# A change to a kernel

A Trainium2 kernel in Tile. Each change is traced through the code before it is run; then its result is given, and at the end why.

## The inputs

From the reference program:

~~~python
D_MODEL = 1024
BATCH = 1
SEQ = 512
DEPTH = 1
CTX_LEN = 256
GRID_W = 64
EPS = 1e-6
MIX_WIDTH = D_MODEL
GLA_WIDTH = MIX_WIDTH // 2
DIFF_WIDTH = MIX_WIDTH - GLA_WIDTH
GLA_HEADS = 4
GLA_DV = GLA_WIDTH // GLA_HEADS
GLA_DK = GLA_DV // 2
GLA_QK = GLA_HEADS * GLA_DK
GLA_GATE_RANK = 16
GLA_GATE_NORM = 16.0
GLA_CHUNK = 64
DIFF_HEADS = 4
DIFF_DV = DIFF_WIDTH // DIFF_HEADS
DIFF_DH = DIFF_DV // 2
ROPE_BASE = 10000.0
ROPE_AXIS_DIM = DIFF_DH // 2
Q_BLOCK = 128
FFN_HIDDEN = ((8 * D_MODEL // 3 + 255) // 256) * 256
IN_SIZES = (GLA_QK, GLA_QK, GLA_WIDTH, GLA_WIDTH, 2 * GLA_GATE_RANK, DIFF_WIDTH, DIFF_WIDTH, DIFF_WIDTH)
W_IN_COLS = sum(IN_SIZES)
CHUNK = 64
D_FF = 2816
A_HEADS = 8
A_HEAD_DIM = 64
A_Q_W = A_HEADS * A_HEAD_DIM
IDX_HEADS = 8
IDX_DIM = 64
TOPK_MAX = 256
B_HEADS = 8
QK_NOPE = 64
QK_ROPE = 32
V_DIM = 64
Q_LORA = 384
KV_LORA = 256
B_V_W = B_HEADS * V_DIM
ROPE_THETA = 10000.0
NUM_BUCKETS = 32
MAX_DISTANCE = 128
IN_COLS = sum(IN_SIZES_2)
def setup_inputs(seed=0):
    out = dict(first_inputs(seed))
    for name, value in second_inputs(seed + 1).items():
        if name != "x":
            out[name + "_2"] = value
    return out
def setup_inputs(seed=0):
    import zlib
    import numpy as np
    out = dict(_drawn_inputs(seed))
    spreads = {}
    factors = {'b_mod': 3.929,
     'norm1_g': 8.0,
     'gla_gate_bias': 8.0,
     'gla_norm_g': 8.0,
     'diff_q_norm_g': 8.0,
     'diff_k_norm_g': 8.0,
     'diff_lambda_q': 8.0,
     'diff_lambda_k': 8.0,
     'diff_norm_g': 36.022,
     'norm2_g': 8.0,
     'b_ada_2': 4.072,
     'g_ffn1_2': 8.0,
     'g_mix_2': 7.828,
     'g_cq_2': 8.0,
     'w_uq_2': 3.414,
     'g_ckv_2': 8.0,
     'w_uk_2': 3.861,
     'rel_bias_2': 20.722,
     'g_ffn2_2': 7.447}
    for name, (base, spread) in spreads.items():
        noise = np.random.default_rng([zlib.crc32(name.encode()), seed]).standard_normal(out[name].shape)
        drawn = base * np.exp(spread * noise) if base else spread * noise
        out[name] = __import__('jax').numpy.asarray(drawn.astype(out[name].dtype))
    for name, factor in factors.items():
        out[name] = (out[name] * factor).astype(out[name].dtype)
    return out
~~~

## The kernel

This version passes the check below. Parts that the changes do not touch are left out, as marked.

~~~python
from contextlib import ExitStack
from itertools import islice
import numpy as np
import concourse.bass as bass
import concourse.tile as tile
from concourse import mybir
from concourse._compat import with_exitstack
F32 = mybir.dt.float32
F32R = mybir.dt.float32r
BF16 = mybir.dt.bfloat16
I32 = mybir.dt.int32
U8 = mybir.dt.uint8
AF = mybir.ActivationFunctionType
ALU = mybir.AluOpType
AX = mybir.AxisListType
NT = 512
NCX = 256
KD = 8
EPS = 1e-6
BIG = 1.0e30
TAKEN = -3.0e38
LEVELS = (64, 32, 16, 8, 4, 2, 1)
GROUPS = ((0, 5), (5, 5), (10, 5), (15, 7))
NHID = 22
NA, NE, ND = 14, 4, 20
PG, PB, PC = 2, 4, 2
def _bucket_steps():
    n_at = list(range(0, 8)) + [8, 12, 16, 23, 32, 46, 64, 91]
    order, steps = [15], [-float(1 << 30)]
    for b in range(14, -1, -1):
        order.append(b)
        steps.append(-(n_at[b + 1] - 1.0))
    for b in range(1, 16):
        order.append(16 + b)
        steps.append(float(n_at[b]))
    return order, steps
def _constants():
    p = np.arange(128)
    cols = {}
# ... lines 40 to 74 left out
_CONST_A = ("ident", "perm", "dmask", "freq", "steps", "q4mask")
def _feat(v):
    v = np.asarray(v)
    v = v.reshape(v.shape[:-1] + (v.shape[-1] // 128, 128))
    return np.moveaxis(v, -1, 0)
def _rows(w, kt):
    w = np.asarray(w)
    m = w.shape[1] // 128
    return np.ascontiguousarray(w.reshape(kt, 128, m, 128).transpose(2, 1, 0, 3)).reshape(m, 128, kt * 128)
def _modw(w):
    w = np.asarray(w)
    n = w.shape[1] // 1024
    return np.ascontiguousarray(w.reshape(8, 128, n, 8, 4, 32).transpose(2, 0, 1, 4, 3, 5)).reshape(n, 8, 128, 1024)
_SMALLS = (
# ... lines 89 to 92 left out
def pack(inp):
# ... lines 94 to 111 left out
    order, _ = _bucket_steps()
# ... lines 113 to 118 left out
    sm["rb"] = np.tile(rb, (4, 1))
    sm["rb_prev"] = np.tile(rp, (4, 1))
# ... lines 121 to 135 left out
    out["w_gd"] = np.ascontiguousarray(np.tile(gd.reshape(8, 128, 32).transpose(1, 0, 2), (1, 1, 4))).reshape(128, 1024)
    def tokw(v, per):
        kt, n = v.shape[0] // 128, v.shape[1]
        return np.ascontiguousarray(v.reshape(kt // per, per, 128, n).transpose(0, 2, 1, 3)).reshape(kt // per, 128, per * n)
# ... lines 140 to 146 left out
    out["w_out"] = _rows(g["w_out"][0], 8)
    def ffn(a, b, name):
        t = _rows(a, 8)
        out[name + "_in"] = np.ascontiguousarray(t.reshape(2, NHID, 128, 1024).transpose(1, 2, 0, 3)).reshape(NHID, 128, 2048)
        for i, (k0, n) in enumerate(GROUPS):
            out[f"{name}_out{i}"] = _rows(b[k0 * 128:(k0 + n) * 128], n)
# ... lines 153 to 170 left out
def kernel_body(ctx: ExitStack, tc: tile.TileContext, A: dict, out: bass.AP, dbg=None):
    nc = tc.nc
    V, SC, PE, GP = nc.vector, nc.scalar, nc.tensor, nc.gpsimd
    const = ctx.enter_context(tc.tile_pool(name="const", bufs=1))
    sp = ctx.enter_context(tc.tile_pool(name="s", bufs=1))
    sq_p = ctx.enter_context(tc.tile_pool(name="sq", bufs=5))
    wr = ctx.enter_context(tc.tile_pool(name="wr", bufs=3))
    wh = ctx.enter_context(tc.tile_pool(name="wh", bufs=8))
    wl = ctx.enter_context(tc.tile_pool(name="wl", bufs=8))
    dram = ctx.enter_context(tc.tile_pool(name="dram", bufs=1, space=bass.MemoryType.DRAM))
    tiny = ctx.enter_context(tc.tile_pool(name="tiny", bufs=10))
    ps_p = ctx.enter_context(tc.tile_pool(name="ps", bufs=1, space=bass.MemoryType.PSUM))
    def S(name, dt=F32):
        return sp.tile([128, 1024], dt, tag="a", name=name, bufs=NA)
    def E(name, dt=F32):
        return sp.tile([128, 1024], dt, tag="e", name=name, bufs=NE)
    def D(name, dt=F32):
        return sp.tile([128, 1024], dt, tag="d", name=name, bufs=ND)
    def SQ(name):
        return sq_p.tile([128, 256], F32, tag="sq", name=name)
    def T(name, n=4, dt=F32):
        t = tiny.tile([128, 16], dt, tag="t", name=name)
        return t[:, :n]
    def M(name, n=8):
        t = tiny.tile([128, 16], F32, tag="m", name=name, bufs=8)
        return t[:, :n]
    def G(name="g"):
        return ps_p.tile([128, 512], F32, tag="g", name=name, bufs=PG)
    def B(name="a"):
        return ps_p.tile([128, 512], F32, tag="b", name=name, bufs=PB)
    def C(name="c"):
        return ps_p.tile([128, 512], F32, tag="c", name=name, bufs=PC)
    def see(name, ap):
        if dbg is not None and name in dbg:
            nc.sync.dma_start(out=dbg[name], in_=ap)
    c3 = const.tile([128, 24], F32, name="c3")
    nc.scalar.dma_start(out=c3, in_=A["c3"])
    widths = {"ident": 128, "perm": 128, "dmask": 32, "freq": 16, "steps": 1, "q4mask": 32}
    ca = const.tile([128, sum(widths.values())], F32, name="ca")
# ... lines 210 to 215 left out
    smalls = const.tile([128, sum(w for _, w in _SMALLS)], F32, name="smalls")
# ... lines 217 to 222 left out
    def x_tiles(src, queue):
        xs[:] = [D(f"x{i}") for i in range(4)]
        for i in range(4):
            queue.dma_start(out=xs[i], in_=src[:, 2 * i:2 * i + 2, :])
    def xk(k):
        return xs[k // 2][:, (k % 2) * 512:(k % 2) * 512 + 512]
# ... lines 229 to 232 left out
    ones = const.tile([128, 128], F32, name="ones")
    V.memset(ones, 1.0)
    csil = const.tile([128, 24], F32, name="csil")
    SC.activation(csil, c3, AF.Silu)
    modx = const.tile([128, 48], F32, name="modx")
    modc = const.tile([128, 16], F32, name="modc")
    mod2 = const.tile([128, 72], F32, name="mod2")
    def mod_raw(src):
        raw = wr.tile([128, 1024], F32, tag="raw", name="raw")
        nc.sync.dma_start(out=raw, in_=src)
        return raw
    def mod_close(ps, dst, bias):
        t = SQ("modt")
        q8 = lambda a: a.rearrange("p (q r) -> p q r", r=32)
        V.tensor_tensor(q8(t), q8(ps), cs["dmask"].unsqueeze(1).to_broadcast([128, 8, 32]), op=ALU.mult)
        r = T("modr", 8)
        V.tensor_reduce(r, q8(t), axis=AX.X, op=ALU.add)
        V.tensor_tensor(dst, r, bias, op=ALU.add)
    def mod_mm(p, lhsT, src, first, last):
        for g in range(4):
            PE.matmul(p[32 * g:32 * g + 32, :256], lhsT=lhsT, rhs=src[:, 256 * g:256 * g + 256],
                      start=first, stop=last, tile_position=(0, 32 * g))
    def mod_vec(src, ci, dst, bias, pool=False):
        acc = D("macc")
        for k in range(KD):
            raw = mod_raw(src[k])
            c = csil[:, ci * 8 + k:ci * 8 + k + 1]
            if pool:
                SC.activation(raw if k else acc, raw, AF.Copy, scale=c)
                if k:
                    GP.tensor_tensor(acc, acc, raw, op=ALU.add)
            elif k == 0:
                V.tensor_scalar(acc, raw, c, None, op0=ALU.mult)
# ... lines 266 to 271 left out
    class Pieces:
        def __init__(self, tiles, width):
            self.tiles, self.width = tiles, width
        def __getitem__(self, key):
            i = key[1].start // self.width
            o = i * self.width
            return self.tiles[i][:, key[1].start - o:key[1].stop - o]
    def split_w(raw, n, eng=None):
        hi = wh.tile([128, 512], F32R, tag="hi", name="hi")
        lo = wl.tile([128, 512], F32R, tag="lo", name="lo")
        SC.copy(hi[:, :n], raw)
        (eng or V).tensor_tensor(lo[:, :n], raw, hi[:, :n].bitcast(F32), op=ALU.subtract)
        return hi, lo
    def load_w(src, n, eng=None, width=512):
        raw = wr.tile([128, 1024], F32, tag="raw", name="raw")
        nc.sync.dma_start(out=raw[:, :n], in_=src)
        ts = [split_w(raw[:, o:min(o + width, n)], min(width, n - o), eng) for o in range(0, n, width)]
        return tuple(Pieces(t, width) for t in zip(*ts))
    def mm3(ps, whi, wlo, xh, xl, first, last):
        PE.matmul(ps, lhsT=whi, rhs=xh, start=first, stop=False)
        PE.matmul(ps, lhsT=whi, rhs=xl, start=False, stop=False)
        PE.matmul(ps, lhsT=wlo, rhs=xh, start=False, stop=last)
    def mul(w, kt, ps, f, ks=None):
        hi, lo = w
        for k in ks or range(kt):
            c = slice(k * 128, k * 128 + 128)
            xh, xl = f(k)
            mm3(ps, hi[:, c], lo[:, c], xh, xl, k == 0, k == kt - 1)
    def half(f, hf):
        return lambda k: tuple(a[:, hf * 256:hf * 256 + 256] for a in f(k))
    def proj(src, kt, jobs, eng=None):
        w = load_w(src, kt * 128, eng)
        for ps, f in jobs:
            mul(w, kt, ps, f)
    def proj_halves(srcs, kt, outs, f):
        ws = [load_w(s, kt * 128) for s in srcs]
        for hf in range(2):
            for k in range(kt):
                c = slice(k * 128, k * 128 + 128)
                xh, xl = f(hf)(k)
                for (hi, lo), ps in zip(ws, outs):
                    mm3(ps[:, hf * 256:hf * 256 + 256], hi[:, c], lo[:, c], xh, xl, k == 0, k == kt - 1)
    def proj_tok(src, kt, per, n, toks):
        us = [load_w(src[u], per * n) for u in range(kt // per)]
        for f, evac in toks:
            ps = G("ptok")
            for k in range(kt):
                xh, xl = f(k)
                hi, lo = us[k // per]
                c = slice((k % per) * n, (k % per) * n + n)
                PE.matmul(ps[:, :n], lhsT=xh, rhs=hi[:, c], start=k == 0, stop=False)
                PE.matmul(ps[:, :n], lhsT=xh, rhs=lo[:, c], start=False, stop=False)
                PE.matmul(ps[:, :n], lhsT=xl, rhs=hi[:, c], start=False, stop=k == kt - 1)
            evac(ps[:, :n])
            yield
    def emit(*gens):
        for g in gens:
            for _ in g:
                pass
    def chain(*gens):
        for g in gens:
            yield from g
    def step(g, n):
        for _ in islice(g, n):
            pass
    def pipeline(units, fill=None, n=0):
        live, units = [], iter(units)
        while True:
            for u in list(live):
                if next(u, StopIteration) is StopIteration:
                    live.remove(u)
            u = next(units, None)
            if u is not None:
                next(u)
                live.append(u)
            elif not live:
                return
            if fill is not None:
                step(fill, n)
    def split(dst_hi, dst_lo, src):
        SC.copy(dst_hi, src)
        V.tensor_tensor(dst_lo, src, dst_hi.bitcast(F32), op=ALU.subtract)
    def rsq(v, n):
        y, t = T("rsy", n), T("rst", n)
        V.tensor_scalar(y.bitcast(I32), v.bitcast(I32), -0.5, 1597463007.0, op0=ALU.mult, op1=ALU.add)
        for _ in range(3):
            V.scalar_tensor_tensor(t, y, -0.5, y, op0=ALU.mult, op1=ALU.mult)
            V.tensor_tensor(t, t, v, op=ALU.mult)
            V.scalar_tensor_tensor(y, t, 1.5, y, op0=ALU.add, op1=ALU.mult)
        return y
# ... lines 362 to 382 left out
    def modulated(ks, src, r, gs, sh, dst):
        for k in ks:
            hi, lo, *t = dst(k)
            t = t[0] if t else SQ("mt")
            V.scalar_tensor_tensor(t, src(k), gs[:, k:k + 1], r, op0=ALU.mult, op1=ALU.mult)
            SC.activation(hi, t, AF.Identity, bias=sh[:, k:k + 1])
            V.scalar_tensor_tensor(lo, t, sh[:, k:k + 1], hi.bitcast(F32), op0=ALU.add, op1=ALU.subtract)
    def gains(g, scale, name):
        t = const.tile([128, 8], F32, name=name)
        V.scalar_tensor_tensor(t, scale, 1.0, g, op0=ALU.add, op1=ALU.mult)
        return t
    def pair(t):
        return t[:, 0:512], t[:, 512:1024]
    def xh_(hf):
        return lambda k: xk(k)[:, hf * 256:hf * 256 + 256]
    def norm_x(g, scale, sh, name):
        h, gs = [], []
        def go(hf):
            if not h:
                gs.append(gains(g, scale, name))
                h.extend(D(f"h{k}", F32R) for k in range(KD))
            r = norm_factor(xh_(hf), f"r{hf}")
            modulated(range(KD), xh_(hf), r, gs[0], sh, half(lambda k: pair(h[k]), hf))
        return (lambda k: pair(h[k])), go
    def add_out(ps, m, gate, hf=None):
        x = xk(m) if hf is None else xh_(hf)(m)
        V.scalar_tensor_tensor(x, ps, gate[:, m:m + 1], x, op0=ALU.mult, op1=ALU.add)
    def out_gemm(srcs, kt, f2, gate, after, halves=False, fill=0, last=None):
        if not halves:
            ms = range(4 if after is not None else KD)
            two = [(load_w(srcs[m], kt * 128), G("dn")) for m in range(2)]
            for ks in (range(kt - 1), range(kt - 1, kt)):
                for w, ps in two:
                    mul(w, kt, ps, f2(None), ks)
            for m in ms:
                if m < 2:
                    ps = two[m][1]
                else:
                    ps, w = G("dn"), load_w(srcs[m], kt * 128)
                    if m == KD - 1 and last is not None:
                        last()
                    mul(w, kt, ps, f2(None))
                add_out(ps, m, gate)
                for _ in range(fill):
                    bg()
        else:
            ws = [load_w(srcs[m], kt * 128) for m in range(4)]
            pss = [B("dn") for _ in range(4)]
            for hf in range(2):
                for m in range(4):
                    mul(ws[m], kt, pss[m][:, hf * 256:hf * 256 + 256], f2(hf))
            for m in range(4):
                add_out(pss[m], m, gate)
        if after is not None:
            ms = range(4, KD)
            ws = [load_w(srcs[m], kt * 128) for m in ms]
            for hf in range(2):
                for m, w in zip(ms, ws):
                    ps = B("dn")
                    mul(w, kt, ps[:, :256], f2(hf))
                    add_out(ps[:, :256], m, gate, hf)
                after(hf)
    def by_half(f):
        return lambda hf: f if hf is None else half(f, hf)
    background = []
    def bg():
        while background:
            try:
                next(background[0])
                return
            except StopIteration:
                background.pop(0)
    def norm_f(g, scale, sh, name):
        N, tt, misc_ = {}, {}, []
        def go(hf):
            if not misc_:
                misc_.append(gains(g, scale, name))
                dsh = const.tile([128, 4], F32, name=name + "d")
                V.tensor_tensor(dsh, sh[:, 4:8], sh[:, 0:4], op=ALU.subtract)
                misc_.append(dsh)
            for kh in range(2):
                tt[kh, hf] = S(f"tt{kh}{hf}")
                N[kh, hf] = [D(f"hq{kh}{hf}", F32R) for _ in range(2)]
            r = norm_factor(xh_(hf), f"r{hf}")
            def dst(k):
                c = slice((k % 4) * 256, (k % 4) * 256 + 256)
                hi, lo = N[k // 4, hf]
                return hi[:, c], lo[:, c], tt[k // 4, hf][:, c]
            modulated(range(KD), xh_(hf), r, misc_[0], sh, dst)
        def combine():
            dsh = misc_[1]
            c = lambda j: slice(j * 256, j * 256 + 256)
            t11, t12, t21, t22 = tt[0, 0], tt[0, 1], tt[1, 0], tt[1, 1]
            def done(key, t):
                hi, lo = N[key] = [S("hs", F32R) for _ in range(2)]
                split(hi, lo, t)
            V.tensor_tensor(t11, t12, t11, op=ALU.subtract)
            done("s1", t11)
            for j in range(4):
                V.scalar_tensor_tensor(t12[:, c(j)], t22[:, c(j)], dsh[:, j:j + 1], t12[:, c(j)], op0=ALU.add, op1=ALU.subtract)
            for j in range(4):
                V.scalar_tensor_tensor(t22[:, c(j)], t22[:, c(j)], sh[:, 4 + j:5 + j], t11[:, c(j)], op0=ALU.add, op1=ALU.subtract)
            done("s2", t22)
            done("s3", t12)
            for j in range(4):
                V.scalar_tensor_tensor(t21[:, c(j)], t21[:, c(j)], sh[:, 4 + j:5 + j], t22[:, c(j)], op0=ALU.add, op1=ALU.subtract)
            done("s4", t21)
        def f(hf):
            def at_(k):
                c = slice((k % 4) * 256, (k % 4) * 256 + 256)
                return tuple(a[:, c] for a in N[k // 4, hf])
            return at_
        return (N, f, combine), go
    def ffn(name, h, gate, after):
        N, f, combine = h
        src = lambda i, x: A[name + "_in"][i][:, x * 1024:x * 1024 + 1024]
        def prep(i):
            a, b, n = S("wga"), S("wup"), S("wsum")
            nc.sync.dma_start(out=b, in_=src(i, 1))
            nc.sync.dma_start(out=a, in_=src(i, 0))
            q0, q1 = slice(0, 512), slice(512, 1024)
            GP.tensor_tensor(n[:, q0], b[:, q0], b[:, q1], op=ALU.add)
            GP.tensor_tensor(n[:, q1], n[:, q0], a[:, q0], op=ALU.subtract)
            GP.tensor_tensor(b[:, q0], a[:, q0], b[:, q0], op=ALU.subtract)
            w = {x: split_w(t, 512) for x, t in (("a11", a[:, q0]), ("a12", a[:, q1]))}
            GP.tensor_tensor(a[:, q0], a[:, q1], n[:, q1], op=ALU.subtract)
            for x, t in (("s1", n[:, q0]), ("s2", n[:, q1]), ("s3", b[:, q0]), ("s4", a[:, q0]), ("a22", b[:, q1])):
                w[x] = split_w(t, 512)
            return w
        def part(ps, w, key):
            (hi, lo), (xh, xl) = w, N[key]
            for k in range(4):
                cw, cx = slice(k * 128, k * 128 + 128), slice(k * 256, k * 256 + 256)
                mm3(ps, hi[:, cw], lo[:, cw], xh[:, cx], xl[:, cx], k == 0, k == 3)
        def seven(w):
            X, Y, W, Z = G("p15"), B("p24"), G("p63"), B("p7")
            ps = [t[:, o:o + 256] for t, o in ((X, 0), (Y, 0), (X, 256), (W, 0), (Z, 0), (W, 256), (Y, 256))]
            u = E("u")
            c11, c12, c21, c22 = (u[:, j * 256:j * 256 + 256] for j in range(4))
            add = lambda o, x, y: V.tensor_tensor(o, x, y, op=ALU.add)
            part(ps[0], w["a11"], (0, 0))
            SC.copy(c21, ps[0])
            part(ps[1], w["a12"], (1, 0))
            add(c11, c21, ps[1])
            SC.activation(c11, c11, AF.Silu)
            part(ps[2], w["s1"], "s1")
            part(ps[3], w["s2"], "s2")
            add(c21, c21, ps[3])
            add(c12, c21, ps[2])
            part(ps[4], w["s3"], "s3")
            add(c22, c12, ps[4])
            add(c21, c21, ps[4])
            part(ps[5], w["s4"], (1, 1))
            add(c12, c12, ps[5])
            SC.activation(c12, c12, AF.Silu)
            part(ps[6], w["a22"], "s4")
            add(c21, c21, ps[6])
            return close(u, u[:, 0:512], u[:, 512:1024])
        def close(u, g_, up):
            V.tensor_tensor(u[:, 0:512], g_, up, op=ALU.mult)
            hd = D("hid", F32R)
            split(hd[:, 0:512], hd[:, 512:1024], u[:, 0:512])
            return hd
        ps = [(G("gate"), B("up")) for _ in range(2)]
        proj_halves([src(i, x) for i in range(2) for x in range(2)], KD, [p for q in ps for p in q], f)
        ws = {2: prep(2)}
        combine()
        hid, gi = [], 0
        for pgt, pup in ps:
            u = E("u")
            SC.activation(u[:, 0:512], pgt, AF.Silu)
            hid.append(close(u, u[:, 0:512], pup))
        for i in range(2, NHID):
            hid.append(seven(ws.pop(i)))
            k0, n = GROUPS[gi]
            more = lambda: ws.__setitem__(i + 1, prep(i + 1))
            if i + 1 < k0 + n:
                more()
            if i > 4:
                bg()
            if i + 1 == k0 + n:
                out_gemm(A[f"{name}_out{gi}"], n, by_half(lambda k: pair(hid[k])), gate, after if i + 1 == NHID else None,
                         fill=1, last=more)
                hid, gi = [], gi + 1
    gs_c = const.tile([128, 8], F32, name="gs_c")
    gs_1 = const.tile([128, 8], F32, name="gs_1")
    hx = [D(f"hx{k}", F32R) for k in range(KD)]
    hcp = [D(f"hc{k}", F32R) for k in range(4)]
    hx_k = lambda k: pair(hx[k])
    def hc_k(k):
        b = (k % 2) * 512
        return hcp[k // 2][:, b:b + 256], hcp[k // 2][:, b + 256:b + 512]
    ctx_k = lambda k: cT[k // 4][:, (k % 4) * 256:(k % 4) * 256 + 256]
    fsb = []
    for src in (ctx_k, xh_(0), xh_(1)):
        t = SQ("fac")
        V.tensor_copy(t, norm_factor(src, "r"))
        fsb.append(t)
    for hq in range(2):
        pm = G("modp")
        for k in range(KD):
            raw = mod_raw(A["w_mod0"][hq, k])
            for g in range(4):
                PE.matmul(pm[32 * g:32 * g + 2, 0:256], lhsT=csil[:, k:16:8], rhs=raw[:, g * 256:g * 256 + 256],
                          start=k == 0, stop=k == KD - 1, tile_position=(0, 32 * g))
        row = S("mrow")
        for g in range(4):
            (SC.copy if g % 2 else V.tensor_copy)(row[0:2, g * 256:g * 256 + 256], pm[32 * g:32 * g + 2, 0:256])
        pt = B("mrT")
        for i in range(8):
            PE.transpose(pt[:, 2 * i:2 * i + 2], row[0:2, i * 128:i * 128 + 128], ident[0:2, 0:2])
        q4 = slice(hq * 4, hq * 4 + 4)
        v2 = lambda t: t.rearrange("p (v q) -> p v q", q=8)[:, :, q4]
        p4 = pt[:, 0:16].rearrange("p (v q c) -> p c v q", v=2, c=2)
        for ci, m in ((1, modc), (0, modx[:, 0:16])):
            V.tensor_tensor(v2(m[:, 0:16]), p4[:, ci], v2(sm["b_mod"][:, 0:16]), op=ALU.add)
        for gs, m in ((gs_c, modc), (gs_1, modx)):
            V.scalar_tensor_tensor(gs[:, q4], m[:, 8 + hq * 4:12 + hq * 4], 1.0, sm["norm1_g"][:, q4], op0=ALU.add, op1=ALU.mult)
        ks = range(hq * 4, hq * 4 + 4)
        modulated(ks, ctx_k, fsb[0], gs_c, modc, hc_k)
        for hf in range(2):
            modulated(ks, xh_(hf), fsb[1 + hf], gs_1, modx, half(hx_k, hf))
# ... lines 605 to 611 left out
    mul(w, KD, psx, hx_k)
    SC.copy(gdn[:, 512:768], psc[:, :NCX])
    SC.copy(gdn[:, 0:512], psx)
    seg = S("seg")
    nc.scalar.dma_start(out=seg[:, 0:512], in_=A["const_seg"])
    V.memset(seg[:, 512:768], 1.0)
    nbias = const.tile([128, 4], F32, name="nbias")
# ... lines 619 to 630 left out
        V.tensor_scalar(t, u, 30.0, None, op0=ALU.min)
# ... lines 632 to 634 left out
        SC.activation(t, t, AF.Ln, bias=1.0)
    for t, u in zip(ga, gu):
        V.tensor_tensor(u, u, t, op=ALU.max)
    cf, eb, cec = S("cf"), S("eb"), S("cec")
    tb = const.tile([128, 8], F32, name="tb")
# ... lines 640 to 646 left out
    V.tensor_copy(tb, c4(eb)[:, :, 127])
    V.tensor_tensor(eb, eb, gu[1], op=ALU.subtract)
    V.tensor_tensor(cec[:, 512:1024], cec[:, 512:1024], gu[2][:, 512:1024], op=ALU.subtract)
    see("cf", cf)
    see("eb", eb)
    gq, gk, gkc = S("gq"), S("gk"), S("gkc")
    for m in range(2):
        ps, pc = G(), G()
        proj(A["w_fm"][m], KD, [(pc[:, :NCX], hc_k), (ps, hx_k)])
        SC.copy(gkc[:, m * 256:m * 256 + 256], pc[:, :NCX])
        SC.copy(gk[:, m * 512:m * 512 + 512], ps)
    for m in range(2):
        ps = G()
        proj(A["w_fm"][2 + m], KD, [(ps, hx_k)])
        SC.activation(gq[:, m * 512:m * 512 + 512], ps, AF.Copy, scale=0.125)
    def tok_k(t):
        if t < 2:
            return lambda k: tuple(a[:, t * 128:t * 128 + 128] for a in hc_k(k))
        return lambda k: tuple(a[:, (t - 2) * 128:(t - 2) * 128 + 128] for a in hx_k(k))
    def tok_store(dst):
        def put(t):
            return lambda ps: SC.copy(dst[t // 2][:, (t % 2) * 512:(t % 2) * 512 + 512], ps)
        return [(tok_k(t), put(t)) for t in range(6)]
    gv = [S(f"gv{i}") for i in range(3)]
# ... lines 671 to 673 left out
    dec = const.tile([128, 16], F32, name="dec")
# ... lines 675 to 677 left out
    def state(srcs, prev, a, dst):
# ... lines 679 to 681 left out
        for k_ap, _ in srcs:
            for p in range(2):
                PE.transpose(ps[:, i * 128:i * 128 + 128], k_ap(p), ident)
                i += 1
        SC.copy(kk[:, :i * 128], ps[:, :i * 128])
        ps = B("st")
        for p in range(2):
# ... lines 689 to 691 left out
        for p in range(2):
            for e in range(2):
                r = slice(64 * e, 64 * e + 64)
                s_ap = ps[r, p * 256 + e * 128:p * 256 + e * 128 + 128]
                d_ap = dst[r, p * 128:p * 128 + 128]
                if prev is None:
                    SC.copy(d_ap, s_ap)
                else:
                    V.scalar_tensor_tensor(d_ap, prev[r, p * 128:p * 128 + 128], a(p)[r], s_ap, op0=ALU.mult, op1=ALU.add)
    def states():
# ... lines 702 to 717 left out
        kx = [S("kf"), S("kb")]
        V.tensor_tensor(c4(kx[0]), cl_b, c4(cf), op=ALU.subtract)
        SC.activation(kx[0], kx[0], AF.Exp, scale=-1.0 / 16)
        SC.activation(kx[1], eb, AF.Exp, scale=-1.0 / 16)
# ... lines 722 to 731 left out
    lev = const.tile([128, 896], U8, name="lev")
# ... lines 733 to 736 left out
    def block(e, cp, i):
        j, p = divmod(i, 2)
        ch = 2 * cp + j
        return slice(64 * e, 64 * e + 64), slice(p * 512 + ch * 128, p * 512 + ch * 128 + 128), (p, ch)
    def level(li, h):
        if h:
# ... lines 743 to 746 left out
            em = d4(eb)[:, :, 1, 0:1].to_broadcast([128, nb, h])
            V.tensor_tensor(d4(qq)[:, :, 1, :], d4(cf)[:, :, 1, :], cm, op=ALU.subtract)
            V.tensor_tensor(d4(qq)[:, :, 0, :], em, d4(eb)[:, :, 0, :], op=ALU.subtract)
            GP.tensor_tensor(d4(kk)[:, :, 0, :], cm, d4(cf)[:, :, 0, :], op=ALU.subtract)
            GP.tensor_tensor(d4(kk)[:, :, 1, :], d4(eb)[:, :, 1, :], em, op=ALU.subtract)
            SC.activation(qq, qq, AF.Exp, scale=-1.0 / 16)
            SC.activation(kk, kk, AF.Exp, scale=-1.0 / 16)
# ... lines 754 to 757 left out
        for cp in range(2):
# ... lines 759 to 763 left out
            for e in range(2):
                d = at[cp][:, e * 512:e * 512 + 512]
                if li == 0:
                    SC.copy(d, ps[e])
                else:
                    m = lev[:, (li - 1) * 128:li * 128]
# ... lines 770 to 774 left out
    def levels():
        for li, h in enumerate(LEVELS + (0,)):
            level(li, h)
            yield
    ogn = []
    def outputs():
        qf, qb = S("gqf"), S("gqb")
        SC.activation(qf, cf, AF.Exp, scale=-1.0 / 16)
        V.tensor_tensor(qf, qf, gq, op=ALU.mult)
        V.tensor_tensor(c4(qb), tb_b, c4(eb), op=ALU.subtract)
        SC.activation(qb, qb, AF.Exp, scale=-1.0 / 16)
        V.tensor_tensor(qb, qb, gq, op=ALU.mult)
        yield
        ogn.extend(S(f"ogn{i}") for i in range(2))
        for cp in range(2):
            pss = [B("go") for _ in range(2)]
            for i in range(4):
                for z, q in enumerate((qf, qb, None)):
                    for e in range(2):
                        r, q_c, (p, ch) = block(e, cp, i)
                        d = pss[e][:, i * 128:i * 128 + 128]
                        if q is not None:
                            PE.matmul(d, lhsT=q[r, q_c], rhs=st[z][r, ch * 256 + p * 128:ch * 256 + p * 128 + 128],
                                      start=z == 0, stop=False)
# ... lines 799 to 810 left out
    dng = const.tile([128, 2], F32, name="dng")
# ... lines 812 to 817 left out
    lam = const.tile([128, 4], F32, name="lam")
# ... lines 819 to 854 left out
        GP.tensor_tensor(g8(a2), g8(a), y.unsqueeze(2).to_broadcast([128, 8, 64]), op=ALU.mult)
        return a2
    def flip(a):
        pt = B("dnT")
        for hd in range(4):
            PE.transpose(pt[:, hd * 128:hd * 128 + 128], a[:, hd * 128:hd * 128 + 128], ident)
        return pt
    rows = lambda c: (slice(64 * c, 64 * c + 64), slice(64 - 64 * c, 128 - 64 * c))
    K2 = [{}, {}]
    def put_k(t):
        def go(ps):
            pt = flip(normed(ps, 1, t, 1.0))
            i = 2 if t < 2 else (t - 2) // 2
            for c in range(2):
                r = rows(c)[0]
                if t % 2 == 0:
                    K2[c][i] = D(f"k2{c}{i}", F32R)
                d = K2[c][i].rearrange("p (h k) -> p h k", h=4)[:, :, (t % 2) * 128:(t % 2) * 128 + 128]
                SC.copy(d[0:64], c4(pt[r]))
                V.tensor_tensor(d[64:128], c4(pt[r]), d[0:64].bitcast(F32), op=ALU.subtract)
        return go
    qn_t = lambda qt: qn[qt // 2][:, (qt % 2) * 512:(qt % 2) * 512 + 512]
    def put_q(t):
        def go(ps):
            if t % 2 == 0:
                qn.append(D("qn"))
            normed(ps, 0, t, 0.125, qn_t(t - 2))
        return go
    def stack_q(qt):
        pt = flip(qn_t(qt))
        Q = [S(f"q2{c}", F32R) for c in range(2)]
        for c in range(2):
            r = rows(c)[0]
            SC.copy(Q[c][0:64, 0:512], pt[r])
            SC.copy(Q[c][64:128, 0:512], pt[r])
            V.tensor_tensor(Q[c][0:64, 512:1024], pt[r], Q[c][0:64, 0:512].bitcast(F32), op=ALU.subtract)
        return Q
    dv = [D(f"dv{i}") for i in range(3)]
# ... lines 893 to 895 left out
    def gr_proj():
        gr.extend(S(f"gr{i}") for i in range(2))
        for m in range(4):
            ps = G()
            proj(A["w_fm"][4 + m], KD, [(ps, hx_k)])
            SC.copy(gr[m // 2][:, (m % 2) * 512:(m % 2) * 512 + 512], ps)
            yield
    def mod_1(v, pool=False):
        return mod_vec(A["w_mod"][v], 0, modx[:, 16 + 8 * v:24 + 8 * v], sm["b_mod"][:, 16 + 8 * v:24 + 8 * v], pool)
    mods = chain(*(mod_1(v, True) for v in range(4)))
    fill = chain(proj_tok(A["w_gv"], KD, 2, 512, tok_store(gv)), proj_tok(A["w_dv"], KD, 2, 512, tok_store(dv)))
    for _ in levels():
        step(fill, 2)
        step(mods, 3)
    emit(fill)
    fill = proj_tok(A["w_dk"], KD, 2, 512, [(tok_k(t), put_k(t)) for t in range(6)])
    for _ in states():
        step(fill, 1)
        step(mods, 1)
    emit(fill, mods)
    fill = chain(proj_tok(A["w_dq"], KD, 2, 512, [(tok_k(t), put_q(t)) for t in range(2, 6)]), gr_proj())
    for _ in outputs():
        step(fill, 2)
    emit(fill)
    gmx, dmx = [{}, {}], [{}, {}]
    def tile_of(ts, q, x):
        if x not in ts[q // 2]:
            ts[q // 2][x] = D("mx", F32R)
        return ts[q // 2][x].rearrange("p (h i) -> p h i", h=4)[:, :, (q % 2) * 128:(q % 2) * 128 + 128]
    Qs, po_, fac_ = {}, {}, {}
    def unit(qt, hd):
        if hd == 0:
            if qt == 0:
                Qs[0] = stack_q(0)
            fac_[qt] = tiny.tile([128, 16], F32, tag="f", name="dfac", bufs=2)
        if hd == 2 and qt < 3:
            Qs[qt + 1] = stack_q(qt + 1)
        Q2, fac = Qs[qt], fac_[qt]
# ... lines 934 to 961 left out
        aT = S("aT")
        SC.copy(aT[:, 0:512], p0)
        SC.copy(aT[:, 512:768], p1[:, 0:256])
        yield
        for j in range(6):
# ... lines 967 to 971 left out
        od = po_[qt]
        SC.copy(od[:, hd * 128:hd * 128 + 128], p1[:, 256:384])
        if hd < 3:
            return
# ... lines 976 to 982 left out
        V.tensor_tensor(y, y, fac[:, 0:4], op=ALU.mult)
        GP.tensor_tensor(c4(od[:, 0:512]), c4(od[:, 0:512]), y.unsqueeze(2).to_broadcast([128, 4, 128]), op=ALU.mult)
        yield
        yield
# ... lines 987 to 990 left out
        SC.activation(tile_of(dmx, qt, 0), c4(pt), AF.Copy, scale=dng[:, 0:1])
        V.scalar_tensor_tensor(tile_of(dmx, qt, 1), c4(pt), dng[:, 0:1], tile_of(dmx, qt, 0).bitcast(F32), op0=ALU.mult, op1=ALU.subtract)
    def merge():
        for t in gr:
# ... lines 995 to 998 left out
        for ch in range(4):
# ... lines 1000 to 1004 left out
            for i in range(2):
                V.scalar_tensor_tensor(c4(t[:, i * 256:i * 256 + 256]), c4(pt[:, i * 256:i * 256 + 256]), dng[:, 1:2],
                                       gr[i].rearrange("p (h i) -> p h i", h=2)[:, :, ch * 128:ch * 128 + 128], op0=ALU.mult, op1=ALU.mult)
            split(tile_of(gmx, ch, 0), tile_of(gmx, ch, 1), c4(t[:, 0:512]))
            yield
    pipeline([unit(qt, hd) for qt in range(4) for hd in range(4)], merge(), 1)
    x_tiles(A["xT"], nc.scalar)
    def mk(hf):
        def f(k):
            ts = gmx if k < 4 else dmx
            return tuple(ts[hf][x][:, (k % 4) * 256:(k % 4) * 256 + 256] for x in range(2))
        return f
    hpi = const.tile([128, 1], F32, name="hpi")
    crow = const.tile([128, 192], BF16, name="crow")
    first = const.tile([128, 2], F32, name="first")
    dl = const.tile([128, 8], F32, name="dl")
    co = const.tile([128, 3, 32], BF16, name="co")
    tabs = {}
    def tables():
        pos_i = S("pos_i", I32)
# ... lines 1025 to 1049 left out
        SC.activation(cb, cb, AF.Sin, scale=-1.0, bias=hpi)
        SC.activation(r1, r1, AF.Sin)
        ctok, rot2 = S("ctok"), D("rot2")
        tabs["rot2"] = rot2
        yield
        for t in range(4):
# ... lines 1056 to 1061 left out
        for x in range(2):
            pt = C("trT")
            for t in range(4):
                c = slice(x * 512 + t * 128, x * 512 + t * 128 + 128)
                PE.transpose(pt[:, t * 128:t * 128 + 128], ctok[:, c], ident)
            SC.copy(rot2[:, x * 512:x * 512 + 512], pt)
        yield
        ph, pf2 = S("ph", I32), S("pf2")
        V.tensor_single_scalar(ph[:, 128:256], pos_i[:, 128:256], 12, op=ALU.arith_shift_right)
        V.tensor_single_scalar(ph[:, 512:1024], pos_i[:, 512:1024], 12, op=ALU.arith_shift_right)
        V.tensor_single_scalar(pos_i[:, 128:256], pos_i[:, 128:256], 4095, op=ALU.bitwise_and)
        V.tensor_single_scalar(pos_i[:, 512:1024], pos_i[:, 512:1024], 4095, op=ALU.bitwise_and)
        rel = D("rel")
        tabs["rel"] = rel
        V.tensor_copy(first[:, 0:1], ph[:, 512:513])
        V.tensor_copy(first[:, 1:2], pos_i[:, 512:513])
        pj, thr = rel[:, 512:1024], rel[:, 128:256]
        for c in (slice(512, 1024), slice(128, 256)):
            V.tensor_copy(pf2[:, c], ph[:, c])
            V.tensor_copy(rel[:, c], pos_i[:, c])
            V.tensor_scalar(pf2[:, c], pf2[:, c], first[:, 0:1], 4096.0, op0=ALU.subtract, op1=ALU.mult)
            V.scalar_tensor_tensor(rel[:, c], rel[:, c], first[:, 1:2], pf2[:, c], op0=ALU.subtract, op1=ALU.add)
        V.tensor_scalar(thr, thr, cs["steps"], None, op0=ALU.add)
        V.tensor_tensor(dl, sm["rb"], sm["rb_prev"], op=ALU.subtract)
        cw = SQ("cw")
        V.tensor_tensor(cw[:, 0:32].rearrange("p (q h) -> p q h", h=8), dl.unsqueeze(1).to_broadcast([128, 4, 8]),
                        cs["q4mask"].rearrange("p (q h) -> p q h", h=8), op=ALU.mult)
        for i in range(3):
            V.tensor_copy(co[:, i, :], cw[:, 0:32])
            if i < 2:
                V.tensor_copy(cw[:, 32:64], co[:, i, :])
                V.tensor_tensor(cw[:, 0:32], cw[:, 0:32], cw[:, 32:64], op=ALU.subtract)
        t = SQ("chunk")
        nc.scalar.dma_start(out=t[:, 0:192], in_=A["const_chunk"])
        V.tensor_copy(crow, t[:, 0:192])
        yield
    emit(tables())
    h, go = norm_f(sm["norm2_g"], modx[:, 32:40], modx[:, 24:32], "gs_2")
    out_gemm(A["w_out"], KD, mk, modx[:, 16:24], go, True)
    for v in range(9):
        background.append(mod_vec(A["w_ada"][v], 2, mod2[:, 8 * v:8 * v + 8], sm["b_ada"][:, 8 * v:8 * v + 8]))
    h_, go = norm_f(sm["g_ffn1"], mod2[:, 8:16], mod2[:, 0:8], "gs_3")
    ffn("f0", h, modx[:, 40:48], go)
    gt1, gt2, gt3 = (const.tile([128, 8], F32, name=f"hg{i}") for i in range(3))
    V.tensor_scalar(gt1, mod2[:, 16:24], 0.5, None, op0=ALU.mult)
    h2_k, go = norm_x(sm["g_mix"], mod2[:, 32:40], mod2[:, 24:32], "gs_4")
    ffn("f1", h_, gt1, go)
    for t, v in ((gt2, 5), (gt3, 8)):
        V.tensor_scalar(t, mod2[:, 8 * v:8 * v + 8], 0.5, None, op0=ALU.mult)
    spill = dram.tile([128, KD, NT], F32, name="spill")
    for i in range(4):
        nc.scalar.dma_start(out=spill[:, 2 * i:2 * i + 2, :], in_=xs[i])
    def stack(ps, scale, hi_ap, lo_ap):
        SC.activation(hi_ap, ps, AF.Copy, scale=scale)
        V.scalar_tensor_tensor(lo_ap, ps, scale, hi_ap.bitcast(F32), op0=ALU.mult, op1=ALU.subtract)
    qi = [S(f"qi{i}", F32R) for i in range(4)]
    pqi = [G() if i < 2 else B() for i in range(4)]
    proj_halves([A["w2"][m] for m in range(4)], KD, pqi, by_half(h2_k))
    for m in range(4):
        for e in range(2):
            a, b = rows(e)
            c = slice(e * 384, e * 384 + 384)
            stack(pqi[m][a, 128:512], 0.125, qi[m][a, c], qi[m][b, c])
    ki = S("ki", F32R)
    ps = G()
    proj(A["w2"][4], KD, [(ps, h2_k)])
    split(ki[:, 0:512], ki[:, 512:1024], ps)
    misc = S("misc")
    ps = G()
    proj(A["w2"][5], KD, [(ps, h2_k)])
    SC.copy(misc[:, 0:512], ps)
    pt = C("mT")
    for t in range(4):
        PE.transpose(pt[:, t * 128:t * 128 + 128], misc[:, t * 128:t * 128 + 128], ident)
    V.tensor_copy(misc[:, 512:1024], pt)
    mtok = lambda t, a, b: misc[:, 512 + t * 128 + a:512 + t * 128 + b]
    wi = const.tile([128, 32], F32, name="wi")
    for t in range(4):
        V.tensor_scalar(wi[:, t * 8:t * 8 + 8], mtok(t, 96, 104), 8.0 ** -0.5, None, op0=ALU.mult)
    selt = S("sel")
    sel = selt[:, 512:1024].bitcast(BF16)
    V.tensor_copy(sel.rearrange("p (q h) -> p q h", h=8), ident.unsqueeze(2).to_broadcast([128, 128, 8]))
    mneg = D("mneg").bitcast(BF16).rearrange("p (t k) -> p t k", k=512)
    mn = lambda qt: mneg[:, qt, :]
    V.memset(mn(0), 0.0)
    V.memset(mn(0)[0:64, 64:128], -BIG)
    def select():
# ... lines 1149 to 1168 left out
        for qt in range(1, 4):
# ... lines 1170 to 1176 left out
            V.tensor_scalar(mn(qt)[:, :nk], w0, -2.0e38, -BIG, op0=ALU.is_ge, op1=ALU.mult)
    rot2 = tabs["rot2"]
    def rotate(src, rws, dst):
        ps = C("rt")
        PE.matmul(ps, lhsT=cs["perm"], rhs=src, start=True, stop=True)
        t = E("rtt")
        V.tensor_tensor(t[rws, 0:512], ps[rws], rot2[rws, 512:1024], op=ALU.mult)
        V.tensor_tensor(t[rws, 512:1024], src[rws], rot2[rws, 0:512], op=ALU.mult)
        V.tensor_tensor(dst, t[rws, 0:512], t[rws, 512:1024], op=ALU.add)
    cqn = [[D(f"cq{hf}{x}", F32R) for x in range(2)] for hf in range(2)]
    ckn = [D(f"ck{hf}", F32R) for hf in range(2)]
    def latent(src, per, n, g, dst, bank):
# ... lines 1189 to 1192 left out
        for t in range(4):
# ... lines 1194 to 1196 left out
            for k in range(KD):
                xh, xl = (a[:, t * 128:t * 128 + 128] for a in h2_k(k))
                hi, lo = us[k // per]
                c = slice((k % per) * n, (k % per) * n + n)
                PE.matmul(d, lhsT=xh, rhs=hi[:, c], start=k == 0, stop=False)
                PE.matmul(d, lhsT=xh, rhs=lo[:, c], start=False, stop=False)
                PE.matmul(d, lhsT=xl, rhs=hi[:, c], start=False, stop=k == KD - 1)
            SC.activation(sq[:, (t % 2) * 512:(t % 2) * 512 + n], d, AF.Square, accum_out=v[:, t:t + 1])
            parts.append(d)
# ... lines 1206 to 1208 left out
        for t in range(4):
# ... lines 1210 to 1212 left out
            for j in range(kt):
                PE.transpose(pt[:, j * 128:j * 128 + 128], r[:, j * 128:j * 128 + 128], ident)
            hi, lo = (d.rearrange("p (k i) -> p k i", i=256)[:, :, (t % 2) * 128:(t % 2) * 128 + 128] for d in dst(t // 2))
            split(hi, lo, c4(pt[:, :n]))
            yield
    g_lat = S("g_lat")
# ... lines 1219 to 1221 left out
    def lat_proj(src, kt, f2):
        w = load_w(src, kt * 128)
        ps = G("lp")
        for hf in range(2):
            mul(w, kt, ps[:, hf * 256:hf * 256 + 256], f2(hf))
        return ps
# ... lines 1228 to 1230 left out
    def latents():
# ... lines 1232 to 1234 left out
        yield from proj_tok(A["w_uv"], 2, 2, 512, [
            (lambda k, t=t: tuple(a[:, (t % 2) * 128:(t % 2) * 128 + 128] for a in ckv_h(t // 2)(k)),
             lambda ps, t=t: SC.copy(vb[t // 2][:, (t % 2) * 512:(t % 2) * 512 + 512], ps)) for t in range(4)])
        qh.extend(S(f"qh{i}") for i in range(4))
        for m in range(2):
            ps = lat_proj(A["w_uq"][m], 3, cq_h)
            t = E("qpe")
            SC.copy(t[:, 0:512], ps)
            yield
            rotate(t[:, 0:512], slice(0, 128), t[:, 512:1024])
# ... lines 1245 to 1254 left out
        for hd in range(8):
            (SC.copy if hd % 2 else V.tensor_copy)(hs(kh, hd)[64:96], kp[64:96, 0:512])
        yield
        for m in range(4):
            ps = lat_proj(A["w_uk"][m], 2, ckv_h)
            for e in range(2):
                SC.copy(hs(kh, 2 * m + e)[0:64], ps[64 * e:64 * e + 64])
            yield
    qa, kas = [], []
    def qa_proj():
        qa.extend(S(f"qa{i}", F32R) for i in range(4))
        for m in range(4):
            ps = G()
            proj(A["w2"][6 + m], KD, [(ps, h2_k)], GP)
            for e in range(2):
                a, b = rows(e)
# ... lines 1271 to 1276 left out
        ps = G()
        proj(A["w2"][10], KD, [(ps, h2_k)], GP)
        split(ka[:, 0:512], ka[:, 512:1024], ps)
        yield
    sigs = {}
    def gates():
        for m in range(KD):
            sigs[m] = S("sig")
            for z in range(2):
                ps = G("gl")
                proj(A["w2"][11 + 8 * z + m], KD, [(ps, h2_k)], GP if m < 4 else None)
                SC.activation(sigs[m][:, z * 512:z * 512 + 512], ps, AF.Tanh, scale=0.5)
                yield
    pick, qap, gate = select(), qa_proj(), gates()
    for i, _ in enumerate(latents()):
        step(pick, 2)
# ... lines 1293 to 1295 left out
    def softmax(ps, e, pool):
        mx = M("mx")
        V.tensor_reduce(mx[:, 0:1], ps, axis=AX.X, op=ALU.max, negate=True)
        SC.activation(e, ps, AF.Exp, bias=mx[:, 0:1], accum_out=mx[:, 2:3])
        V.reciprocal(mx[:, 3:4], mx[:, 2:3])
        if pool:
            GP.tensor_tensor(e, e, mx[:, 3:4].to_broadcast([128, e.shape[1]]), op=ALU.mult)
        else:
            V.tensor_scalar(e, e, mx[:, 3:4], None, op0=ALU.mult)
    bo = {}
    def unit_b(hp, qt):
# ... lines 1307 to 1318 left out
        for e in es:
            pt = C("bT")
            for j in range(qt + 1):
                PE.transpose(pt[:, j * 128:j * 128 + 128], e[:, j * 128:j * 128 + 128], ident)
            SC.copy(e[:, 512:512 + nk], pt[:, :nk])
        yield
        if qt == 0:
# ... lines 1326 to 1334 left out
        if qt == 3:
            split(ob[hp][:, 0:512], ob[hp][:, 512:1024], po)
    see("ob", ob[0].bitcast(F32))
    emit(qap)
    def mix_fill():
        some = islice(gate, 6)
        for i in range(19):
            step(pick, 2)
            if i % 3 == 2:
                step(some, 1)
            yield
    fill = mix_fill()
# ... lines 1347 to 1420 left out
    h, go = norm_f(sm["g_ffn2"], mod2[:, 56:64], mod2[:, 48:56], "gs_5")
    out_gemm(A["w_out2"], KD, by_half(lambda k: pair(y[k])), gt2, go)
    def final(hf):
        r = norm_factor(xh_(hf), "rf")
        for k in range(KD):
            t = SQ("yo")
            V.scalar_tensor_tensor(t, xh_(hf)(k), sm["g_final"][:, k:k + 1], r, op0=ALU.mult, op1=ALU.mult)
            nc.sync.dma_start(out=out[k][:, hf * 256:hf * 256 + 256], in_=t)
    ffn("f2", h, gt3, final)
def kernel(**inputs):
    import concourse.bacc as bacc
    from concourse.bass_utils import run_bass_kernel_spmd
    arrays = {f"in_{k}_dram": v for k, v in pack(inputs).items()}
    nc = bacc.Bacc("TRN2", target_bir_lowering=False, num_devices=1)
    aps = {k[3:-5]: nc.dram_tensor(k, v.shape, mybir.dt.from_np(v.dtype), kind="ExternalInput").ap() for k, v in arrays.items()}
    out = nc.dram_tensor("out_0_dram", (KD, 128, NT), F32, kind="ExternalOutput").ap()
    with tile.TileContext(nc) as tc:
        kernel_body(tc, aps, out)
    r = run_bass_kernel_spmd(nc, [arrays], core_ids=[0])
    y = r.results[0]["out_0_dram"]
    return np.ascontiguousarray(y.reshape(1, KD * 128, NT).transpose(0, 2, 1))
~~~

## The check

Each version is built for the chip and then run in the instruction-level simulator with its race detector on. The run must end, and the outputs must be finite and agree with the reference within bounds. A version can fail by a data race, a semaphore race, a deadlock, NaN or inf, wrong values, a read of memory that it has not written, or a refusal by the build. The simulator fills memory that was never written with NaN and refuses most reads of bytes that still belong to an earlier tile. Tile gives a tile its slot at its first write; tiles of one tag take their slots in the order in which the code first writes them, while other ready work may be reordered; a deadlock over slots is found when the kernel is built. The race detector takes semaphore waits and drains, with what follows from them, as order. Queue order serves between TensorE's matmuls and transposes, except in the row-tile case below; on another engine it does not order a compute instruction's write after an earlier compute instruction's read, whatever the distance. It also counts as data races, when nothing orders them, two engines on one PSUM bank and 32-partition quadrant, reads included; two matmuls from different row tiles of one tiling mode into one bank and quadrant; and two Pool instructions in which different Q7 cores both read or both write the same 16 partitions, the cores being counted from each operand's start partition. A wait on an engine's compute instruction covers its earlier compute instructions. Most reads of SBUF or PSUM bytes last written under another tensor's name are refused, padding included.

## Change 1, to the kernel above

~~~diff
--- before.py
+++ after.py
@@ -423,8 +423,9 @@
                         last()
                     mul(w, kt, ps, f2(None))
                 add_out(ps, m, gate)
-                for _ in range(fill):
-                    bg()
+                if m > 1:
+                    for _ in range(fill):
+                        bg()
         else:
             ws = [load_w(srcs[m], kt * 128) for m in range(4)]
             pss = [B("dn") for _ in range(4)]
@@ -473,27 +474,28 @@
             dsh = misc_[1]
             c = lambda j: slice(j * 256, j * 256 + 256)
             t11, t12, t21, t22 = tt[0, 0], tt[0, 1], tt[1, 0], tt[1, 1]
-            def done(key, t):
+            def done(key, t, eng):
                 hi, lo = N[key] = [S("hs", F32R) for _ in range(2)]
-                split(hi, lo, t)
+                SC.copy(hi, t)
+                eng.tensor_tensor(lo, t, hi.bitcast(F32), op=ALU.subtract)
             V.tensor_tensor(t11, t12, t11, op=ALU.subtract)
-            done("s1", t11)
+            done("s1", t11, GP)
             for j in range(4):
                 V.scalar_tensor_tensor(t12[:, c(j)], t22[:, c(j)], dsh[:, j:j + 1], t12[:, c(j)], op0=ALU.add, op1=ALU.subtract)
             for j in range(4):
                 V.scalar_tensor_tensor(t22[:, c(j)], t22[:, c(j)], sh[:, 4 + j:5 + j], t11[:, c(j)], op0=ALU.add, op1=ALU.subtract)
-            done("s2", t22)
-            done("s3", t12)
+            done("s2", t22, V)
+            done("s3", t12, GP)
             for j in range(4):
                 V.scalar_tensor_tensor(t21[:, c(j)], t21[:, c(j)], sh[:, 4 + j:5 + j], t22[:, c(j)], op0=ALU.add, op1=ALU.subtract)
-            done("s4", t21)
+            done("s4", t21, V)
         def f(hf):
             def at_(k):
                 c = slice((k % 4) * 256, (k % 4) * 256 + 256)
                 return tuple(a[:, c] for a in N[k // 4, hf])
             return at_
         return (N, f, combine), go
-    def ffn(name, h, gate, after):
+    def ffn(name, h, gate, after, fill=1, before=None):
         N, f, combine = h
         src = lambda i, x: A[name + "_in"][i][:, x * 1024:x * 1024 + 1024]
         def prep(i):
@@ -558,11 +560,13 @@
             more = lambda: ws.__setitem__(i + 1, prep(i + 1))
             if i + 1 < k0 + n:
                 more()
-            if i > 4:
+            if i > 4 and i + 1 < k0 + n:
                 bg()
+            if i + 1 == NHID and before is not None:
+                before()
             if i + 1 == k0 + n:
                 out_gemm(A[f"{name}_out{gi}"], n, by_half(lambda k: pair(hid[k])), gate, after if i + 1 == NHID else None,
-                         fill=1, last=more)
+                         fill=fill, last=more)
                 hid, gi = [], gi + 1
     gs_c = const.tile([128, 8], F32, name="gs_c")
     gs_1 = const.tile([128, 8], F32, name="gs_1")
@@ -1105,7 +1109,12 @@
     gt1, gt2, gt3 = (const.tile([128, 8], F32, name=f"hg{i}") for i in range(3))
     V.tensor_scalar(gt1, mod2[:, 16:24], 0.5, None, op0=ALU.mult)
     h2_k, go = norm_x(sm["g_mix"], mod2[:, 32:40], mod2[:, 24:32], "gs_4")
-    ffn("f1", h_, gt1, go)
+    def keep():
+        for n in ("rot2", "rel"):
+            t = S(n)
+            nc.scalar.dma_start(out=t, in_=tabs[n])
+            tabs[n] = t
+    ffn("f1", h_, gt1, go, 2, keep)
     for t, v in ((gt2, 5), (gt3, 8)):
         V.tensor_scalar(t, mod2[:, 8 * v:8 * v + 8], 0.5, None, op0=ALU.mult)
     spill = dram.tile([128, KD, NT], F32, name="spill")
~~~

### Trace

1. Hunks in order.
- `out_gemm`: `bg()` is skipped for m = 0, 1; this moves the trace position of the `mod_vec` steps (tags `raw`, `d`, tile `mod2`).
- `done`: the `lo` subtract goes to `eng`, GpSimd for s1 and s3, VectorE for s2 and s4; tag `a` tiles [128, 1024], output F32R.
- `ffn` gains `fill`, `before`.
- Loop of `ffn`: `bg()` is skipped at the last i of each group; `before()` runs at i = 21; `fill` is passed on.
- `keep`: two new tag `a` tiles, SBUF to SBUF DMA from the `d` tiles `rot2`, `rel`; f1 runs with fill = 2.

2. Are the GpSimd subtracts legal? `t11`, `t12`, `hi`, `lo` are all SBUF, all 128 partitions from partition 0, so each Q7 core stays on its own 16. `split_w(raw, n, eng)` with `eng = GP` in `qa_proj` writes an F32R output from the same instruction form. `t11` is not written after `done("s1")`, and `t12` is final before `done("s3")`. Tile tracks the read of `hi` after `SC.copy`. The values do not change.

3. `bg()` calls in f0, before the change. GROUPS end at i = 4, 9, 14, 21. Loop: i = 5..21, 17 calls. `out_gemm` with `after=None`: `ms = range(8)`, three groups, 24 calls. Last group: `ms = range(4)`, 4 calls, all before `after(hf)`. Total 45. f1 the same: 45.

4. After the change, f0 (fill = 1). Loop: i in 5..21 less 9, 14, 21 gives 14. Groups 0 to 2: m = 2..7, 6 each, 18. Last group: m = 2, 3, 2 calls. Total 34. f1 (fill = 2): 14 + 36 + 4 = 54. Cumulative: 34 by the `after` of f0, 88 by the `after` of f1, against 45 and 90. f2 (fill = 1) adds 34 more.

5. What must be traced by those points? Tile derives dependencies from trace order, so a `mod2` read traced before its write gets no wait.
- `go` of `norm_f(..., mod2[:, 8:16], mod2[:, 0:8])` runs in the `after` of f0: vectors 0, 1.
- `V.tensor_scalar(gt1, mod2[:, 16:24], ...)` right after f0: vector 2.
- `go` of `norm_x` in the `after` of f1: vectors 3, 4.
- `for t, v in ((gt2, 5), (gt3, 8))` right after f1: `mod2[:, 64:72]`, vector 8, and so all nine, since `background` runs in order.

6. The yields of `mod_vec` are left out (lines 266 to 271). Bounds from printed lines follow. When a generator ends, `bg` pops it and advances the next in the same call, so with y yields per vector, vector v ends its body at call y(v+1) if the close precedes the last yield, or y(v+1)+1 if it follows. The passing code has 90 calls for nine vectors: 9y ≤ 90, y ≤ 10.
- y = 8: vector 2 done by call 25, vector 8 by call 73.
- y = 9: calls 28 and 82.
- y = 10: calls 30 and 90; 34 suffices for vector 2, but 88 falls short of 90.
The loop has `KD = 8` trips. y = 10 would need two yields beyond one per trip and would leave the passing code with zero slack. A second count: `mods` holds four vectors and is stepped 3 × 8 = 24 times in `levels()` plus once per `states()` step, then drained by `emit(fill, mods)`; this bounds nothing. For y ≤ 9 the margins are 6 and 6 calls. The printed lines show no shortfall.

7. Does `keep` read unwritten bytes? `nc.scalar.dma_start(out=t, in_=tabs[n])` reads all 1024 columns on 128 partitions.
- `rot2`: `SC.copy(rot2[:, x * 512:x * 512 + 512], pt)` for x = 0, 1 covers columns 0..1023. Fully written.
- `rel = D("rel")`: the printed writes are in `for c in (slice(512, 1024), slice(128, 256))`: `V.tensor_copy(rel[:, c], pos_i[:, c])`, the `scalar_tensor_tensor` on `rel[:, c]`, and `thr = rel[:, 128:256]`. From `rel = D("rel")` to the final `yield` of `tables` no line is left out. Columns 0..127 and 256..511 are not written there.

8. Is there a later writer before `keep`? Between `emit(tables())` and `ffn("f1", ...)` the printed lines are `norm_f`, `out_gemm`, `ffn`, `mod_vec`; none names `tabs`. The lines left out of `mod_vec` and `norm_factor` stand before `tabs` is used and serve general helpers. Users of `tabs["rel"]` come after f1. So 640 of 1024 columns, 2560 bytes per partition, were never written under the name `rel`.

9. Who last wrote those bytes? Tag `d` has 20 slots. `D` tiles made before `rel`: xs 4, hx 8, hcp 4, dv 3, K2 6, macc 4, qn 2, mx 8, xs again 4, rot2 1, which is 44 at least. The slot of `rel` has almost surely served an earlier tile, whose data remains in columns 0..127 and 256..511. The check refuses most reads of bytes last written under another name. Were the slot fresh, the read is of never-written memory, the same class. In the passing code `rel` stays in place and need only be read by written slices; the full-tile DMA is new.

10. Is there a deadlock over tag `a` (14 slots), which the build would find first? At i = 21, `seven(ws.pop(21))` is traced before `before()`. Live `a` tiles: eight `hs` tiles of f1, last read by that `seven`; `wga`, `wup`, `wsum` of `prep(21)`, released once split. 8 + 3 + 2 = 13 ≤ 14. No `more()` follows: `last()` needs m = 7 and `ms = range(4)`. `norm_x` uses `D`, not `S`.
After f1 two slots stay held: `rot2` until the last `rotate`, `rel` until its left-out users. Printed holders: qi 4, ki, misc, selt, g_lat, qh 4, qa 4, sigs. Their lifetimes lie in `select`, `latents`, `unit_a`, `unit_b`, which are left out, so the peak cannot be formed. A deadlock there is possible but not shown. Tag `d` gains two free slots.

11. Ordering of the DMA: Tile waits for the writers of `rel` and `rot2`, and later readers take the new tile; `rot2 = tabs["rot2"]` is read after `keep` has run. Dtypes match, so no cast is asked of the ScalarE queue. No PSUM access is added.

12. Weighing. The read of `rel` columns 0..127 and 256..511 by the `keep` DMA occurs on every schedule, at the end of f1. A slot deadlock in tag `a` would come earlier, at build, but is only possible. A shortfall of `bg()` calls needs y = 10 and would come after `keep`. The forecast is a refused read of stale or unwritten bytes in `rel`.

Verdict before the run: it reads memory that it has not written, or goes out of bounds (chance of passing: 10 in 100).

### Result

The version read memory that it had not written, or went out of bounds.

~~~text
RuntimeError: Attempt to read data for sbuf tensor rel_3774 (id: 555) accessed memory that's potentially conflicting with
  - k202_1739 (line 188, id: 290)
~~~

## Trying a fix

Steps 7 to 9 found this fault: rel_3774 is the source of the `keep` DMA, and k202_1739, the `K2[0][2]` tile named by `f"k2{c}{i}"` and allocated by `D` at line 188, last wrote bytes in the gaps. Only the written slices need copying.

~~~diff
--- before.py
+++ after.py
@@ -1111,7 +1111,8 @@
     h2_k, go = norm_x(sm["g_mix"], mod2[:, 32:40], mod2[:, 24:32], "gs_4")
     def keep():
-        for n in ("rot2", "rel"):
+        for n, spans in (("rot2", ((0, 1024),)), ("rel", ((128, 256), (512, 1024)))):
             t = S(n)
-            nc.scalar.dma_start(out=t, in_=tabs[n])
+            for a, b in spans:
+                nc.scalar.dma_start(out=t[:, a:b], in_=tabs[n][:, a:b])
             tabs[n] = t
     ffn("f1", h_, gt1, go, 2, keep)
~~~

Both `rel` spans are fully written in `tables`, so the refused read is gone, and `rot2` is still copied whole. The patch adds one DMA and no tile, so the slot order that already built is hardly changed. The remaining risk is a second fault after `keep`: a shortfall of `bg()` calls before `gt3`, or a left-out user that depends on another column of `rel`. Both look small. Chance of passing: 88 in 100.

The patched version passed the check.

The run confirms that copying only columns 128 to 255 and 512 to 1023 of `rel` removes the refused read, and that no other fault follows in the simulator; the patched version was not run on a chip. The patch cures the fault and keeps both `S(n)` tiles and every other part of the change, at the price of one more DMA. The other hunks passed together and were not tested alone.

## Why change 1 failed

The deciding rule is the check's: most reads of bytes last written under another tensor's name are refused, and this DMA's read of `rel` was one. No printed line of the kernel before the change reads the whole of `rel`; its readers outside `tables` are left out, and the pass of that kernel implies that they keep to the written slices. On a chip (not run) the DMA would copy stale bytes into columns that later code does not read, as the patched version's pass with those columns unwritten implies, so only the checker objects.

The trace in hindsight. Steps 7 and 9 decided it. Step 8 is false: "640 of 1024 columns, 2560 bytes per partition, were never written"; 640 columns were written, and 384 columns, 1536 bytes, were not. Step 8 also says of the printed lines before f1 "none names `tabs`"; `keep`, defined there, names it, though it writes no byte of the old `rel`. Steps 6 and 10 rested on left-out lines. The patched version retains the `bg()` changes and both `S(n)` tiles, so its pass shows neither a `mod2` shortfall in the simulator nor a tag `a` deadlock at the build.

To carry over. When a change adds a read of a pooled tile, such as a whole-tile copy, list the ranges written under that tile's name before the read; any range outside them holds the slot's previous tenant or memory never written, and for most reads, such a copy included, must be left out of the access pattern or written first.
